# A change to a kernel

A Trainium2 kernel in raw Bass. Each change is traced through the code before it is run; then its result is given, and at the end why.

## The inputs

From the reference program:

~~~python
D_MODEL = 2048
BATCH = 1
SEQ = 512
DEPTH = 1
GRID_W = 64
CTX_LEN = 256
D_FOURIER = D_MODEL // 4
N_FOURIER_GROUPS = 4
FOURIER_GROUP = D_FOURIER // N_FOURIER_GROUPS
D_CONV = D_MODEL // 4
CONV_WIDTH = 31
CONV_PAD = CONV_WIDTH // 2
N_ATT_HEADS = 8
ATT_QK_DIM = 64
ATT_V_DIM = 2 * ATT_QK_DIM
D_ATT = N_ATT_HEADS * ATT_V_DIM
D_MIX = D_FOURIER + D_CONV + D_ATT
QK_COLS = N_ATT_HEADS * 2 * ATT_QK_DIM
ATT_SCALE = 1.0 / math.sqrt(ATT_QK_DIM)
Q_BLOCK = 128
ROPE_BASE = 10000.0
ROPE_PAIRS_PER_AXIS = ATT_QK_DIM // 4
OFF_CONV = D_FOURIER
OFF_Q = OFF_CONV + 2 * D_CONV
OFF_K = OFF_Q + QK_COLS
OFF_V = OFF_K + QK_COLS
D_IN_PROJ = OFF_V + D_ATT
N_GROUPS = 4
EXPERTS_PER_GROUP = 8
N_EXPERTS = N_GROUPS * EXPERTS_PER_GROUP
TOP_K = 2
D_EXPERT = D_MODEL // 4
MOE_BLOCK = 128
N_MOD = 6
LN_EPS = 1e-6
ALPHA = (2.0 * DEPTH) ** 0.25
BETA = (8.0 * DEPTH) ** -0.25
kernel_name = "hybrid_fourier_conv_diffattn_hmoe_dit"
~~~

The reference program's inputs, by name, type and shape:

~~~text
x: float32 [1, 512, 2048]
c: float32 [1, 2048]
ctx: float32 [1, 256, 2048]
c_ctx: float32 [2048]
w_mod: float32 [1, 2048, 12288]
b_mod: float32 [1, 12288]
w_in: float32 [1, 2048, 4608]
b_in: float32 [1, 4608]
w_fourier: float32 [1, 512, 512]
conv_w: float32 [1, 31, 512]
conv_b: float32 [1, 512]
conv_ln_g: float32 [1, 512]
conv_ln_b: float32 [1, 512]
w_pw: float32 [1, 512, 512]
lam_q1: float32 [1, 64]
lam_k1: float32 [1, 64]
lam_q2: float32 [1, 64]
lam_k2: float32 [1, 64]
subln_g: float32 [1, 128]
w_out: float32 [1, 2048, 2048]
ln_a_g: float32 [1, 2048]
ln_a_b: float32 [1, 2048]
w_rg: float32 [1, 2048, 4]
b_rg: float32 [1, 4]
w_re: float32 [1, 2048, 32]
b_re: float32 [1, 32]
w_gate: float32 [1, 32, 2048, 512]
w_up: float32 [1, 32, 2048, 512]
w_down: float32 [1, 32, 512, 2048]
ln_f_g: float32 [1, 2048]
ln_f_b: float32 [1, 2048]
~~~

## The kernel

This version passes the check below. Parts that the changes do not touch are left out, as marked.

~~~python
import math
from contextlib import ExitStack
import concourse.bass as bass
from concourse import mybir
F32, I32 = mybir.dt.float32, mybir.dt.int32
ALU = mybir.AluOpType
ACT = mybir.ActivationFunctionType
AX = mybir.AxisListType
P = 128
D = 2048
KD = D // P
S = 512
C = 256
TS, TC = S // P, C // P
NT = S + C
HEADS, DQ = 8, 64
NF, NCV = 4, 4
CW = 31
# ... lines 19 to 21 left out
N_MODT = 96
N_MOD01 = 2 * KD
NE, NG, EG = 32, 4, 8
DE = 512
KE = DE // P
B = 64
NB = 48
EPS = 1e-6
ALPHA = 2.0 ** 0.25
# ... lines 31 to 36 stand in the diff
               ("iota", NB), ("first", EG), ("val", 2 * TS)):
    CONST[_n] = (_at, _at + _w)
    _at += _w
# ... lines 40 to 46 stand in the diff
N_PARAM = _at
def build(nc, consts, dfts, params, x, ctx_in, w_mod, w_in, b_v, w_fourier, w_pw, w_out, ln_a, ln_f,
          w_r, w_gate, w_up, w_down, out):
    stack = ExitStack()
    with stack:
        arena = stack.enter_context(nc.sbuf_tensor("arena", [P, 207 * 256], F32))
        def at(kb, *shape):
            lo = int(kb * 256)
            n = math.prod(shape)
            v = arena[:, lo:lo + n]
            if len(shape) == 2:
                v = v.rearrange("p (a b) -> p a b", b=shape[1])
            if len(shape) == 3:
                v = v.rearrange("p (a b c) -> p a b c", b=shape[1], c=shape[2])
# ... lines 61 to 69 stand in the diff
        par = lambda n: P_[:, PARAM[n][0]:PARAM[n][1]]
        base = 193 + (N_CONST + N_PARAM) / 256
        mods = at(base, N_MODT, 2)
# ... lines 73 to 80 stand in the diff
        rstd = at(base + 12 / 256, 6, 1)
        half = at(base + 18 / 256, 8)
# ... lines 83 to 97 stand in the diff
        dft_s = at(120, TS, 2, S)
# ... lines 99 to 107 left out
        sig = at(168, NCV, S)
# ... lines 109 to 117 stand in the diff
        zT = at(96, 2, S)
        XH = at(100, TS, D)
# ... lines 120 to 152 left out
        slots_i = at(rt + 18, NB).bitcast(I32)
        gidx_i = at(rt + 18.5, NB).bitcast(I32)
# ... lines 155 to 170 stand in the diff
        params_in = sem("params_in")
        x_in = [sem(f"x_in{t}") for t in range(6)]
# ... lines 173 to 183 stand in the diff
        wf_in = sem("wf_in")
# ... lines 185 to 204 left out
        act_chain = sem("act_chain")
        dve_chain = sem("dve_chain")
        pool_chain = sem("pool_chain")
# ... lines 208 to 217 stand in the diff
        lam_exp = sem("lam_exp")
# ... lines 219 to 242 left out
        rows_out = sem("rows_out")
# ... lines 244 to 253 left out
        slots_scattered = sem("slots_scattered")
# ... lines 255 to 275 stand in the diff
        scattered = sem("scattered")
        y_in = [sem(f"y_in{t}") for t in range(TS)]
# ... lines 278 to 280 left out
        w0_done = sem("w0_done")
        fin_need = sem("fin_need")
        fin_rstd = sem("fin_rstd")
        fin_ready = sem("fin_ready")
# ... lines 285 to 292 stand in the diff
        @block.sync
        def _(sp):
            sp.dma_start(P_, params).then_inc(params_in, 16)
            sp.dma_start(K_, consts).then_inc(consts_in, 16)
            for t in range(TS):
# ... lines 298 to 311 stand in the diff
                        src = w_in[bass.ds(j * 2 + s // 3, 1), :, :]
                    else:
                        src = w_mod[bass.ds(j * 4 + (N_MOD01 + s - 1 - s // 3), 1), :, :]
# ... lines 315 to 321 left out
            sp.dma_start(wr.rearrange("p k n -> p (k n)"), w_r).then_inc(wr_in, 16)
# ... lines 323 to 325 left out
            sp.wait_ge(att_done, HEADS)
            sp.dma_start(Z, x.rearrange("(t p) d -> p t d", p=P)).then_inc(xres_in, 16)
            for n in range(2):
                sp.dma_start(lna_b[:, n, :], ln_a[n:n + 1, :].to_broadcast([P, D])).then_inc(lna_in, 16)
            for m in range(6, KD):
# ... lines 331 to 359 stand in the diff
                sp.wait_ge(fin_ready, t + 1)
                sp.dma_start(out[t * P:(t + 1) * P, :], X1[:, t, :]).then_inc(out_done, 16)
# ... lines 362 to 383 stand in the diff
                    if n >= 4:
                        pe.wait_ge(xt_evac, n - 3)
                    for i, t in enumerate(tiles):
                        if k == 0:
                            pe.wait_ge(xn_ready, t + 1)
# ... lines 389 to 397 stand in the diff
                        mm = nc.tensor.matmul(bank[2 + b][:, 0:C], ring[:, s, k, :], hT[:, k, S:NT],
# ... lines 399 to 410 stand in the diff
                                          start=True, stop=True)
                mm.then_inc(done, 1)
# ... lines 413 to 460 left out
            pe.wait_ge(csilu_done, NCV)
            for m in range(NCV):
                if m >= 2:
                    pe.wait_ge(pw_evac, m - 1)
                for k in range(NCV):
                    mm = nc.tensor.matmul(bank[6 + m % 2][:, :], wpw[:, k, m * P:(m + 1) * P], conv[:, k, :],
                                          start=(k == 0), stop=(k == NCV - 1))
# ... lines 468 to 490 stand in the diff
                if s < ATT_STEPS:
                    h, qb = divmod(s, TS)
# ... lines 493 to 576 left out
# ... lines 577 to 626 stand in the diff
            mm.then_inc(g5_out, 1)
        @block.scalar
        def _(act):
            n_chain = [0]
            def after(ins):
# ... lines 632 to 656 stand in the diff
                    act.wait_ge(xt_out, n + 1)
                    w = C if part else S
                    nc.scalar.activation(hT[:, k, part * S:part * S + w], bank[n % 4][:, 0:w], ACT.Identity,
                                         bias=mods[:, k, part:part + 1], scale=mods[:, KD + k, part:part + 1]).then_inc(xt_evac, 1)
# ... lines 661 to 672 stand in the diff
                    for u in range(2):
                        done_tile(j, u)
                        bias = b_in[:, bass.ds(j * 2 + u, 1)]
# ... lines 676 to 678 left out
                        elif kind == "a":
                            if u == 0:
                                act.wait_ge(glu_zero, 1)
                            o = nc.scalar.activation(glu[:, bass.ds(i, 1), PAD:PAD + S].rearrange("p o n -> p (o n)"), bank[u][:, :], ACT.Identity, bias=bias)
# ... lines 683 to 691 stand in the diff
                    act.wait_ge(f_out, nf + 1)
                    nc.scalar.copy(ab[:, t, 2 * h:2 * h + 2, :], bank[6 + nf % 2][:, :].rearrange("p (g n) -> p g n", g=2)).then_inc(f_evac, 1)
                    nf += 1
            for g in range(NF):
                act.wait_ge(f_out, nf + 1)
                nc.scalar.copy(yT[:, g, :], bank[6 + nf % 2][:, :]).then_inc(f_evac, 1)
                nf += 1
            for m in range(NF):
                act.wait_ge(f_out, nf + 1)
                nc.scalar.copy(mixT[:, m, :], bank[6 + nf % 2][:, :]).then_inc(f_evac, 1)
                nf += 1
            def rope_source(j0, count, scale, bias_all, bias_at, ctx_too):
                with act.Fori(j0, j0 + count) as j:
                    for u in range(2):
# ... lines 706 to 708 left out
                        act.wait_ge(raw_free, j * 2 + (u + 1 - 2 * FAG_IT))
                        main = nc.scalar.activation(rope_raw[:, u, :], bank[u][:, :], ACT.Identity, bias=bias, scale=scale)
                        main.then_inc(rope_raw_done, 1)
                        if ctx_too:
                            nc.scalar.activation(KT[:, bass.ds(i, 1), S:NT].rearrange("p o n -> p (o n)"), bank[2 + u][:, 0:C],
                                                 ACT.Identity, bias=bias).then_inc(ctx_keys_done, 1)
                            act.wait_ge(ctx_keys_done, i + 1)
                        act.wait_ge(rope_raw_done, j * 2 + (u + 1 - 2 * FAG_IT))
                        act.sem_inc(tile_bank_free, 1)
# ... lines 718 to 726 stand in the diff
            for k in range(NCV):
                act.wait_ge(cnorm_done, k + 1)
                nc.scalar.activation(conv[:, k, :], conv[:, k, :], ACT.Silu, bias=par("cln_b")[:, k:k + 1],
                                     scale=par("cln_g")[:, k:k + 1]).then_inc(csilu_done, 1)
            for m in range(NCV):
# ... lines 732 to 743 stand in the diff
# ... lines 744 to 751 left out
                if 1 <= s <= ATT_STEPS:
# ... lines 753 to 757 left out
                    nc.scalar.copy(AT[:, h % 2, 0:4, qb * P:(qb + 1) * P], bank[4][:, :].rearrange("p (k n) -> p k n", n=P)).then_inc(at_evac, 1)
                    act.wait_ge(at_out, 2 * u + 2)
                    nc.scalar.copy(AT[:, h % 2, 4:6, qb * P:(qb + 1) * P], bank[5][:, 0:C].rearrange("p (k n) -> p k n", n=P)).then_inc(at_evac, 1)
                h = head_at(s, 3)
                if h is not None:
                    act.wait_ge(o_copied, h + 1)
# ... lines 764 to 775 stand in the diff
                                     scale=mods[:, 4 * KD + k, 0:1]).then_inc(h_evac, 1)
# ... lines 777 to 780 left out
# ... lines 781 to 799 stand in the diff
            n_chain = [0]
            def after(ins):
                n_chain[0] += 1
                ins.then_inc(dve_chain, 1)
                dve.wait_ge(dve_chain, n_chain[0])
# ... lines 805 to 825 left out
                        o = v.tensor_scalar(conv[:, k, :], glu[:, k, 0:S], cw[:, k, 0:1], par("conv_b")[:, k:k + 1], ALU.mult, ALU.add)
# ... lines 827 to 987 left out
# ... lines 988 to 1021 stand in the diff
                after(v.scalar_tensor_tensor(y0, X1[:, t, :], ALPHA, y0, ALU.mult, ALU.add))
                full_stats(t, y0)
# ... lines 1024 to 1027 left out
                v.tensor_tensor(X1[:, t, :], y0, lnf_b[:, 1, :], ALU.add).then_inc(fin_ready, 1)
        @block.gpsimd
        def _(pool):
            gp = nc.gpsimd
            gp.memset(fill_i[0:B, :], EMPTY).then_inc(fill_ready, 1)
            pool.wait_ge(fill_ready, 1)
            pool.dma_start(slot_dram.rearrange("(p n) o -> p (n o)", n=NB), fill_i[0:B, :]).then_inc(fill_done, 16)
            gp.memset(glu, 0.0).then_inc(glu_zero, 1)
# ... lines 1036 to 1043 stand in the diff
            pool.dma_start(wf, w_fourier.rearrange("(k p) n -> p k n", p=P)).then_inc(wf_in, 16)
            pool.wait_ge(f_out, 8 + NF)
            pool.dma_start(wpw, w_pw.rearrange("(k p) n -> p k n", p=P)).then_inc(wpw_in, 16)
            def rotate(i0, dst, width_at):
                with pool.Fori(0, QK_IT) as i:
                    for u in range(2):
                        pool.wait_ge(raw_ready, i * 2 + (i0 + u + 1))
                        o = dst[:, bass.ds(i * 2 + u, 1), 0:S].rearrange("p o n -> p (o n)")
                        gp.tensor_tensor(rope_raw[:, u, :], rope_raw[:, u, :], cst("cos"), ALU.mult).then_inc(rot, 1)
# ... lines 1053 to 1063 stand in the diff
                root(rstd[:, n // 2, :], z_rstd_need, 6 + n + 1, z_rstd_ready)
            pool.wait_ge(addr_ready, 1)
            for k in range(2):
                for t in range(TS):
                    c = k * TS + t
                    pool.indirect_dma_start(slot_dram, bass.IndirectOffsetOnAxis(ap=addri[:, c:c + 1], axis=0),
                                            vali[:, c:c + 1], None).then_inc(slots_scattered, 16)
# ... lines 1071 to 1098 stand in the diff
                root(rstd[:, t, :], fin_need, t + 1, fin_rstd)
def kernel(**inputs):
# ... lines 1101 to 1127 left out
    def lay(name, v):
# ... lines 1129 to 1135 stand in the diff
    lay("conv_b", cols(f["conv_b"][0]))
# ... lines 1137 to 1140 left out
    lay("b_r", np.broadcast_to(np.concatenate([f["b_rg"][0], f["b_re"][0]])[None, :], (P, NG + NE)))
# ... lines 1142 to 1148 stand in the diff
        "w_gate": f["w_gate"][0], "w_up": f["w_up"][0], "w_down": f["w_down"][0],
# ... lines 1150 to 1157 left out
~~~

## The check

Each version is built for the chip and then run in the instruction-level simulator with its race detector on. The run must end, and the outputs must be finite and agree with the reference within bounds. A version can fail by a data race, a semaphore race, a deadlock, NaN or inf, wrong values, a read of memory that it has not written, or a refusal by the build. The simulator fills memory that was never written with NaN and refuses most reads of bytes that still belong to an earlier tile.

## Change 1, to the kernel above

~~~diff
--- before.py
+++ after.py
@@ -31,6 +31,7 @@
 LAM_INIT = 0.8 - 0.6 * math.exp(0.0)
 ATT_SCALE = 1.0 / math.sqrt(DQ)
 EMPTY = 8192
+CB = 32
 CONST = {}
 _at = 0
 for _n, _w in (("ident", P), ("ones", P), ("upper", P), ("cos", S), ("sin", S), ("dftc", 2 * P),
@@ -40,7 +41,7 @@
 N_CONST = _at
 PARAM = {}
 _at = 0
-for _n, _w in (("c", 2 * KD), ("b_in", 28), ("b_mod", N_MODT), ("conv_w", NCV * CW), ("conv_b", NCV),
+for _n, _w in (("c", KD * CB), ("b_in", 28), ("b_mod", N_MODT), ("conv_w", NCV * CW), ("conv_b", NCV),
                ("cln_g", NCV), ("cln_b", NCV), ("subln", 1), ("lam", 4), ("b_r", NG + NE)):
     PARAM[_n] = (_at, _at + _w)
     _at += _w
@@ -61,9 +62,9 @@
             return v
         sem = lambda name: stack.enter_context(nc.semaphore(name))
         bank = [stack.enter_context(nc.psum_tensor(f"bank{i}", [P, 512], F32)) for i in range(8)]
-        row_dram = nc.dram_tensor("normed_rows", (S, D), F32, kind="Internal").ap()
+        row_dram = nc.dram_tensor("normed_rows", (2 * S, D // 2), F32, kind="Internal").ap()
         slot_dram = nc.dram_tensor("slot_table", (B * NB, 1), I32, kind="Internal").ap()
-        y_dram = nc.dram_tensor("expert_rows", (2 * S, D), F32, kind="Internal").ap()
+        y_dram = nc.dram_tensor("expert_rows", (4 * S, D // 2), F32, kind="Internal").ap()
         K_ = at(193, N_CONST)
         cst = lambda n: K_[:, CONST[n][0]:CONST[n][1]]
         P_ = at(193 + N_CONST / 256, N_PARAM)
@@ -73,8 +74,7 @@
         base += N_MODT * 2 / 256
         wr = at(base, KD, NG + NE)
         base += KD * (NG + NE) / 256
-        silu_c = at(base, KD, 2)
-        base += KD * 2 / 256
+        cond = par("c").rearrange("p (k n) -> p k n", n=CB)
         stats = at(base, 6, 4, 6)
         base += 144 / 256
         mv = at(base, 6, 2)
@@ -83,15 +83,13 @@
         qb8 = at(base + 26 / 256, 8)
         lamt = at(base + 34 / 256, 8)
         g08 = at(base + 42 / 256, 1)
-        nmax = at(base + 43 / 256, 64, 1)
-        zsum = at(base + 107 / 256, 64, 1)
-        rz = at(base + 171 / 256, 64, 1)
-        wtok = at(base + 235 / 256, TS, 2)
-        assert base + 243 / 256 <= 207
+        wtok = at(base + 43 / 256, TS, 2)
+        assert base + 51 / 256 <= 207
         ident, ones, upper = cst("ident"), cst("ones"), cst("upper")
         fill_i = at(144, NB).bitcast(I32)
         hT = at(0, KD, NT)
         ring = at(48, 6, KD, P)
+        ring_row = at(48, 6, D)
         xn = at(96, 6, D)
         uT = at(96, NF, S)
         ab = at(104, TS, NF, 2 * P)
@@ -109,9 +107,11 @@
         glu = at(176, NCV, UW)
         conv = at(176 + NCV * UW / 256, NCV, S)
         bv_b = at(176, HEADS * P)
+        mod_row = [at(kb, S) for kb in (158, 156, 158, 102, 182, 184)]
         AT = at(0, 2, 6, S)
         E = at(24, 2, 2, NT)
         o_sq, o_var = at(36, S), at(38, TS)
+        nmax, zsum, rz = at(41, 64, 1), at(41.25, 64, 1), at(41.5, 64, 1)
         zpart = at(40, 128, 1)
         Z = at(0, TS, D)
         lna_b = at(32, 2, D)
@@ -155,16 +155,18 @@
         cnti = at(rt + 19.5, NE).bitcast(I32)
         OFF_E, OFF_C, OFF_J = 2, 2 + NE, 2 + 2 * NE
         X1 = at(160, TS, D)
-        W = at(0, 12, 4 * DE)
-        xg = at(96, D)
-        xgT = at(104, KD, B)
-        sil = at(108, KE, B)
-        actT = at(109, KE, B)
-        yeT = at(110, KD, B)
-        ye = at(114, D)
-        igat = at(122, 1).bitcast(I32)
-        isca = at(122.25, 1).bitcast(I32)
-        Y = at(0, TS, 2 * D)
+        H2 = D // 2
+        WGU = at(0, 4, 2, 4 * DE)
+        WD = at(64, KE, D)
+        xg = at(96, H2)
+        xgT = at(100, KD, B)
+        gu = at(104, DE)
+        sil = at(106, KE, B)
+        actT = at(107, KE, B)
+        ye = at(108, H2)
+        igat = at(112, 1).bitcast(I32)
+        isca = at(112.25, 1).bitcast(I32)
+        Y = at(0, TS, 2, D)
         lnf_b = at(64, 2, D)
         g5 = at(80, D)
         consts_in = sem("consts_in")
@@ -173,11 +175,14 @@
         wr_in = sem("wr_in")
         ring_full = [sem(f"ring_full{s}") for s in range(6)]
         ring_used = [sem(f"ring_used{s}") for s in range(6)]
-        mod_bank_free = sem("mod_bank_free")
+        mod_out = sem("mod_out")
+        mod_row_ready = sem("mod_row_ready")
+        mod_turned = sem("mod_turned")
+        mod_col_ready = sem("mod_col_ready")
+        mod_biased = sem("mod_biased")
         tile_bank_free = sem("tile_bank_free")
         silu_ready = sem("silu_ready")
         xn_ready = sem("xn_ready")
-        mod1_ready = sem("mod1_ready")
         xt_out = sem("xt_out")
         xt_evac = sem("xt_evac")
         dft_in = sem("dft_in")
@@ -208,10 +213,10 @@
         rope_raw_done = sem("rope_raw_done")
         ctx_keys_done = sem("ctx_keys_done")
         rot = sem("rot")
+        mod_one = sem("mod_one")
         conv_step = sem("conv_step")
         dve_max = sem("dve_max")
-        yeb_half = sem("yeb_half")
-        pe_step = sem("pe_step")
+        ye_free = sem("ye_free")
         pool_step = sem("pool_step")
         v_tile_out = sem("v_tile_out")
         lam_out = sem("lam_out")
@@ -255,21 +260,17 @@
         slots_in = sem("slots_in")
         table_ready = sem("table_ready")
         gidx_ready = sem("gidx_ready")
-        w_full = [sem(f"w_full{c}") for c in range(12)]
-        w_used = [sem(f"w_used{c}") for c in range(12)]
+        w_full = [sem(f"w_full{c}") for c in range(8)]
+        w_used = [sem(f"w_used{c}") for c in range(8)]
         idx_ready = sem("idx_ready")
         gathered = sem("gathered")
         xg_turned = sem("xg_turned")
         xg_scaled = sem("xg_scaled")
         xgT_ready = sem("xgT_ready")
-        gate_out = sem("gate_out")
-        up_out = sem("up_out")
+        gu_ready = sem("gu_ready")
+        gu_turned = sem("gu_turned")
         silu_done = sem("silu_done")
         act_ready = sem("act_ready")
-        down_out = sem("down_out")
-        yeT_a = sem("yeT_a")
-        yeT_b = sem("yeT_b")
-        ye_out = sem("ye_out")
         ye_a = sem("ye_a")
         ye_b = sem("ye_b")
         isca_ready = sem("isca_ready")
@@ -285,8 +286,7 @@
         out_done = sem("out_done")
         FAG_IT, QK_IT = 6, 4
         MOD_IT = FAG_IT + 2 * QK_IT
-        S1_IT, S1_TAIL = N_MOD01 // 6, N_MOD01 % 6
-        filled = lambda s: S1_IT + (s < S1_TAIL)
+        filled = lambda s: (N_MOD01 - s + 5) // 6
         ATT_STEPS = 32
         head_at = lambda s, lag: (s - lag) // 4 if s >= lag and (s - lag) % 4 == 3 and (s - lag) // 4 < HEADS else None
         block = stack.enter_context(nc.Block())
@@ -298,14 +298,15 @@
                 sp.dma_start(xn[:, t, :], x[t * P:(t + 1) * P, :]).then_inc(x_in[t], 16)
             for t in range(TC):
                 sp.dma_start(xn[:, TS + t, :], ctx_in[t * P:(t + 1) * P, :]).then_inc(x_in[TS + t], 16)
+            for s in range(6):
+                sp.sem_inc(ring_used[s], 1)
+            for c in range(8):
+                sp.sem_inc(w_used[c], 1)
             def load(s, src, n):
-                sp.wait_ge(ring_used[s], n - 1)
+                sp.wait_ge(ring_used[s], n)
                 sp.dma_start(ring[:, s, :, :], src).then_inc(ring_full[s], 16)
-            with sp.Fori(0, S1_IT) as i:
-                for s in range(6):
-                    load(s, w_mod[bass.ds(i * 6 + s, 1), :, :].rearrange("o p n -> p (o n)"), i + 1)
-            for s in range(S1_TAIL):
-                load(s, w_mod[S1_IT * 6 + s], filled(s))
+            for n in range(N_MOD01):
+                load(n % 6, w_mod[n], n // 6 + 1)
             with sp.Fori(0, MOD_IT) as j:
                 for s in range(6):
                     if s % 3 == 0:
@@ -331,29 +332,30 @@
                 load(m % 6, w_out[m], wo_base[m % 6] + m // 6 + 1)
             for t in range(TS):
                 sp.wait_ge(xh_ready, t + 1)
-                sp.dma_start(row_dram[t * P:(t + 1) * P, :], XH[:, t, :]).then_inc(rows_out, 16)
+                sp.dma_start(row_dram.rearrange("(t p h) d -> t p (h d)", t=TS, h=2)[t], XH[:, t, :]).then_inc(rows_out, 16)
             sp.wait_ge(slots_scattered, 16 * 2 * TS)
-            sp.dma_start(slots_i[0:B, :], slot_dram.rearrange("(p n) o -> p (n o)", n=NB)).then_inc(slots_in, 16)
+            for h in range(2):
+                sp.dma_start(slots_i[h * B:(h + 1) * B, :], slot_dram.rearrange("(p n) o -> p (n o)", n=NB)).then_inc(slots_in, 16)
             sp.wait_ge(table_ready, 1)
             n_exp = sp.value_load(tab[0:1, 0:1], min_val=1, max_val=NE)
             with sp.Fori(0, n_exp) as j:
                 e = sp.value_load(tab[0:1, bass.ds(j + OFF_E, 1)], min_val=0, max_val=NE - 1)
                 before = sp.value_load(tab[0:1, bass.ds(j + OFF_C, 1)], min_val=0, max_val=NB)
-                for c in range(12):
-                    sp.wait_ge(w_used[c], before)
-                    if c < 8:
-                        w = w_gate if c < 4 else w_up
-                        src = w[bass.ds(e, 1), (c % 4) * 4 * P:(c % 4 + 1) * 4 * P, :].rearrange("o (k p) n -> p (o k) n", p=P)
-                        dst = W[:, c, :].rearrange("p (k n) -> p k n", k=4)
+                for c in range(8):
+                    sp.wait_ge(w_used[c], before + 1)
+                    if c < 4:
+                        for n, w in enumerate((w_gate, w_up)):
+                            src = w[bass.ds(e, 1), c * 4 * P:(c + 1) * 4 * P, :].rearrange("o (k p) n -> p (o k) n", p=P)
+                            sp.dma_start(WGU[:, c, n, :].rearrange("p (k n) -> p k n", k=4), src).then_inc(w_full[c], 16)
                     else:
-                        src = w_down[bass.ds(e, 1), (c - 8) * P:(c - 7) * P, :].rearrange("o p n -> p (o n)")
-                        dst = W[:, c, :]
-                    sp.dma_start(dst, src).then_inc(w_full[c], 16)
+                        src = w_down[bass.ds(e, 1), (c - 4) * P:(c - 3) * P, :].rearrange("o p n -> p (o n)")
+                        sp.dma_start(WD[:, c - 4, :], src).then_inc(w_full[c], 16)
             n_blk = sp.value_load(tab[0:1, 1:2], min_val=1, max_val=NB - 1)
             sp.wait_ge(scattered, n_blk * 16)
-            yv = y_dram.rearrange("(t p k) d -> t p (k d)", p=P, k=2)
-            for t in range(TS):
-                sp.dma_start(Y[:, t, :], yv[t]).then_inc(y_in[t], 16)
+            yv = y_dram.rearrange("(h t p k) d -> t p h k d", h=2, p=P, k=2)
+            for t in range(TS):
+                for h in range(2):
+                    sp.dma_start(Y[:, t, :, h * H2:(h + 1) * H2], yv[t, :, h]).then_inc(y_in[t], 16)
             for n in range(2):
                 sp.dma_start(lnf_b[:, n, :], ln_f[n:n + 1, :].to_broadcast([P, D])).then_inc(lnf_in, 16)
             for t in range(TS):
@@ -362,22 +364,32 @@
             sp.wait_ge(out_done, 16 * TS)
         @block.tensor
         def _(pe):
-            def mod_tile(s, n, b, free):
-                pe.wait_ge(ring_full[s], n * 16)
-                pe.wait_ge(mod_bank_free, free)
-                for k in range(KD):
-                    mm = nc.tensor.matmul(bank[4 + b][:, 0:2], ring[:, s, k, :], silu_c[:, k, :],
-                                          start=(k == 0), stop=(k == KD - 1))
+            taken = [0] * 6
+            def take(s):
+                taken[s] += 1
+                pe.wait_ge(ring_full[s], 16 * taken[s])
+            def mod_tile(s, n):
+                i, k = divmod(n, KD)
+                if k == 0 and i >= 2:
+                    pe.wait_ge(mod_col_ready, i - 1)
+                take(s)
+                for q in range(4):
+                    mm = nc.tensor.matmul(bank[4 + i % 2][32 * q:32 * q + 32, :], cond[:, k, :], ring_row[:, s, q * S:(q + 1) * S],
+                                          start=(k == 0), stop=(k == KD - 1), tile_position=(0, 32 * q))
                 mm.then_inc(ring_used[s], 1)
+            def mod_turn(i):
+                pe.wait_ge(mod_row_ready, i + 1)
+                for q in range(4):
+                    mm = nc.tensor.transpose(bank[4 + i % 2][:, q * P:(q + 1) * P], mod_row[i][:, q * P:(q + 1) * P], ident)
+                mm.then_inc(mod_turned, 1)
             pe.wait_ge(consts_in, 16)
             pe.wait_ge(silu_ready, 1)
-            with pe.Fori(0, S1_IT) as i:
-                for s in range(6):
-                    mod_tile(s, i + 1, s % 2, i * 6 + s + 1)
-            for s in range(S1_TAIL):
-                mod_tile(s, filled(s), s % 2, S1_IT * 6 + s + 1)
+            for n in range(N_MOD01):
+                mod_tile(n % 6, n)
             pe.wait_ge(lam_prod, 1)
             nc.tensor.matmul(bank[7][:, 0:2], ones[0:DQ, :], lamt[0:DQ, 0:2], start=True, stop=True).then_inc(lam_out, 1)
+            mod_turn(0)
+            mod_turn(1)
             for k in range(KD):
                 for part, tiles in enumerate((range(TS), range(TS, TS + TC))):
                     n = 2 * k + part
@@ -389,9 +401,11 @@
                         mm = nc.tensor.transpose(bank[n % 4][:, i * P:(i + 1) * P], xn[:, t, k * P:(k + 1) * P], ident)
                     mm.then_inc(xt_out, 1)
             pe.wait_ge(xt_evac, 2 * KD)
-            def in_tile(s, n, b, free, with_ctx):
-                pe.wait_ge(ring_full[s], n * 16)
-                pe.wait_ge(tile_bank_free, free)
+            n_in = [0]
+            def in_tile(s, b, with_ctx):
+                take(s)
+                n_in[0] += 1
+                pe.wait_ge(tile_bank_free, n_in[0])
                 for k in range(KD):
                     mm = nc.tensor.matmul(bank[b][:, :], ring[:, s, k, :], hT[:, k, 0:S], start=(k == 0), stop=(k == KD - 1))
                     if with_ctx:
@@ -399,12 +413,13 @@
                                               start=(k == 0), stop=(k == KD - 1))
                 mm.then_inc(ring_used[s], 1)
             def project(j0, count, with_ctx):
-                with pe.Fori(j0, j0 + count) as j:
+                for j in range(j0, j0 + count):
                     for u in range(2):
-                        in_tile(3 * u, j + (filled(3 * u) + 1), u, j * 2 + u + 1, with_ctx)
+                        in_tile(3 * u, u, with_ctx)
                         for q in range(2):
-                            s = 3 * u + 1 + q
-                            mod_tile(s, j + (filled(s) + 1), q, j * 4 + (N_MOD01 + 2 * u + q + 1))
+                            mod_tile(3 * u + 1 + q, N_MOD01 + 4 * j + 2 * u + q)
+                    if j in (5, 11):
+                        mod_turn(2 if j == 5 else 3)
             def spread(b, col, done):
                 for t in range(TS):
                     mm = nc.tensor.matmul(bank[b][:, t * P:(t + 1) * P], col[:, t:t + 1].to_broadcast([P, P]), ident,
@@ -468,23 +483,22 @@
                 mm.then_inc(pw_out, 1)
             project(FAG_IT + QK_IT, QK_IT, True)
             for g in range(2):
-                n_in = 28 + 6 * g
                 for s in range(4):
-                    pe.wait_ge(ring_full[s], 16 * (filled(s) + MOD_IT + g + 1))
+                    take(s)
                 for t in range(TS + TC):
-                    pe.wait_ge(tile_bank_free, n_in + t + 1)
+                    n_in[0] += 1
+                    pe.wait_ge(tile_bank_free, n_in[0])
                     for k in range(KD):
                         mm = nc.tensor.matmul(bank[t % 2][:, :].rearrange("p (s n) -> p s n", n=P), hT[:, k, t * P:(t + 1) * P],
                                               ring[:, 0:4, k, :], start=(k == 0), stop=(k == KD - 1))
                     mm.then_inc(v_tile_out, 1)
+                pe.wait_ge(v_tile_out, 6 * (g + 1))
                 for s in range(4):
-                    if s == 0:
-                        pe.wait_ge(v_tile_out, 6 * (g + 1))
                     pe.sem_inc(ring_used[s], 1)
                 for q in range(4):
-                    s = 4 + q % 2
-                    mod_tile(s, filled(s) + MOD_IT + 2 * g + q // 2 + 1, q % 2, N_MOD01 + 4 * MOD_IT + 4 * g + q + 1)
-            pe.wait_ge(mod_bank_free, N_MODT + 2)
+                    mod_tile(4 + q % 2, N_MOD01 + 4 * MOD_IT + 4 * g + q)
+            mod_turn(4)
+            mod_turn(5)
             pe.wait_ge(raw_free, 2 * HEADS + 2)
             pe.wait_ge(tile_bank_free, 28 + 12 + 2)
             for s in range(ATT_STEPS + 6):
@@ -577,50 +591,40 @@
             mm.then_inc(rank_out, 1)
             pe.wait_ge(table_ready, 1)
             n_blk = pe.value_load(tab[0:1, 1:2], min_val=1, max_val=NB - 1)
+            def turn_rows(n):
+                pe.wait_ge(gathered, n * 16 + 16)
+                for k in range(KD // 2):
+                    mm = nc.tensor.transpose(bank[k // 4][:, (k % 4) * P:(k % 4 + 1) * P], xg[:, k * P:(k + 1) * P], ident)
+                mm.then_inc(xg_turned, 1)
+            turn_rows(0)
             with pe.Fori(0, n_blk) as g:
                 j = pe.value_load(tab[0:1, bass.ds(g + OFF_J, 1)], min_val=0, max_val=NE - 1)
-                pe.wait_ge(gathered, g * 16 + 16)
-                pe.wait_ge(ye_b, g)
-                pe.sem_inc(pe_step, 1)
-                for k in range(KD):
-                    mm = nc.tensor.transpose(bank[k // 8][:, (k % 8) * B:(k % 8 + 1) * B], xg[0:B, k * P:(k + 1) * P], ident[0:B, 0:B])
-                mm.then_inc(xg_turned, 1)
                 pe.wait_ge(xgT_ready, g + 1)
-                for half_, bk, done in ((0, 2, gate_out), (1, 3, up_out)):
-                    for c in range(4):
-                        pe.wait_ge(w_full[4 * half_ + c], j * 16 + 16)
-                        w = W[:, 4 * half_ + c, :].rearrange("p (k n) -> p k n", k=4)
-                        for kk in range(4):
-                            k = 4 * c + kk
-                            for m in range(KE):
-                                mm = nc.tensor.matmul(bank[bk][:, m * B:(m + 1) * B], w[:, kk, m * P:(m + 1) * P], xgT[:, k, :],
-                                                      start=(k == 0 and m == 0), stop=(k == KD - 1), skip_group_check=True)
-                        if c < 3:
-                            mm.then_inc(w_used[4 * half_ + c], 1)
-                    mm.then_inc(done, 1)
-                    pe.wait_ge(done, g + 1)
-                    pe.sem_inc(w_used[4 * half_ + 3], 1)
+                for c in range(4):
+                    pe.wait_ge(w_full[c], j * 32 + 32)
+                    for kk in range(4):
+                        k = 4 * c + kk
+                        for n in range(2):
+                            mm = nc.tensor.matmul(bank[2][n * B:(n + 1) * B, :], xgT[:, k, :], WGU[:, c, n, kk * DE:(kk + 1) * DE],
+                                                  start=(k == 0), stop=(k == KD - 1), tile_position=(0, n * B))
+                    mm.then_inc(w_used[c], 1)
+                turn_rows(g + 1)
+                pe.wait_ge(gu_ready, g + 1)
+                for m in range(KE):
+                    mm = nc.tensor.transpose(bank[3][:, m * P:(m + 1) * P], gu[:, m * P:(m + 1) * P], ident)
+                mm.then_inc(gu_turned, 1)
                 pe.wait_ge(act_ready, g + 1)
-                for c in range(4):
-                    pe.wait_ge(w_full[8 + c], j * 16 + 16)
-                    for m in range(KD):
-                        mm = nc.tensor.matmul(bank[4 + m // 8][:, (m % 8) * B:(m % 8 + 1) * B], W[:, 8 + c, m * P:(m + 1) * P],
-                                              actT[:, c, :], start=(c == 0 and m % 8 == 0), stop=(c == KE - 1), skip_group_check=True)
-                    if c < 3:
-                        mm.then_inc(w_used[8 + c], 1)
-                mm.then_inc(down_out, 1)
-                pe.wait_ge(down_out, g + 1)
-                pe.sem_inc(w_used[11], 1)
-                pe.wait_ge(yeT_a, g + 1)
-                pe.wait_ge(yeT_b, g + 1)
-                pe.sem_inc(pe_step, 1)
-                for k in range(KD):
-                    bk = (6, 7, 0, 1)[k // 4]
-                    mm = nc.tensor.transpose(bank[bk][0:B, (k % 4) * P:(k % 4 + 1) * P], yeT[:, k, :], ident)
-                    if k % 8 == 7:
-                        mm.then_inc(ye_out, 1)
+                for c in range(KE):
+                    pe.wait_ge(w_full[4 + c], j * 16 + 16)
+                    for n in range(4):
+                        h, b = n % 2, n // 2
+                        mm = nc.tensor.matmul(bank[4 + b][h * B:(h + 1) * B, :], actT[:, c, :],
+                                              WD[:, c, (2 * h + b) * S:(2 * h + b + 1) * S],
+                                              start=(c == 0), stop=(c == KE - 1), tile_position=(0, h * B))
+                    mm.then_inc(w_used[4 + c], 1)
             pe.wait_ge(ye_a, n_blk)
             pe.wait_ge(ye_b, n_blk)
+            pe.wait_ge(xgT_ready, n_blk + 1)
             for k in range(KD):
                 mm = nc.tensor.matmul(bank[k // 4][:, (k % 4) * P:(k % 4 + 1) * P], mods[:, 5 * KD + k, 0:1].to_broadcast([P, P]),
                                       ident, start=True, stop=True)
@@ -632,25 +636,24 @@
                 n_chain[0] += 1
                 ins.then_inc(act_chain, 1)
                 act.wait_ge(act_chain, n_chain[0])
-            act.sem_inc(mod_bank_free, 2)
             act.sem_inc(tile_bank_free, 2)
             act.wait_ge(params_in, 16)
-            nc.scalar.activation(silu_c, par("c").rearrange("p (k n) -> p k n", n=2), ACT.Silu).then_inc(silu_ready, 1)
-            def mod_evac(s, n, b, t):
-                act.wait_ge(ring_used[s], n)
-                bias = par("b_mod")[:, t:t + 1] if isinstance(t, int) else par("b_mod")[:, bass.ds(t, 1)]
-                dst = mods[:, t, :] if isinstance(t, int) else mods[:, bass.ds(t, 1), :].rearrange("p o n -> p (o n)")
-                return nc.scalar.activation(dst, bank[4 + b][:, 0:2], ACT.Identity, bias=bias).then_inc(mod_bank_free, 1)
-            with act.Fori(0, S1_IT) as i:
-                for s in range(6):
-                    mod_evac(s, i + 1, s % 2, i * 6 + s)
-            for s in range(S1_TAIL):
-                mod_evac(s, filled(s), s % 2, S1_IT * 6 + s)
-            act.wait_ge(mod_bank_free, N_MOD01 + 2)
+            nc.scalar.activation(cond, cond, ACT.Silu).then_inc(silu_ready, 1)
+            ring_need = lambda s, n: act.wait_ge(ring_used[s], n + 1)
+            def mod_row_out(i, s, n):
+                ring_need(s, n)
+                nc.scalar.copy(mod_row[i], bank[4 + i % 2][:, :]).then_inc(mod_row_ready, 1)
+            def mod_cols_out(i):
+                act.wait_ge(mod_turned, i + 1)
+                nc.scalar.copy(mods[:, i * KD:(i + 1) * KD, :].rearrange("p (q c) l -> p c q l", c=4),
+                               bank[4 + i % 2][:, :].rearrange("p (c q r) -> p c q r", c=4, q=4)[:, :, :, 0:2]).then_inc(mod_col_ready, 1)
+            mod_row_out(0, (KD - 1) % 6, (KD - 1) // 6 + 1)
+            mod_row_out(1, (N_MOD01 - 1) % 6, (N_MOD01 - 1) // 6 + 1)
+            mod_cols_out(0)
+            mod_cols_out(1)
             act.wait_ge(lam_out, 1)
             nc.scalar.activation(lamt[:, 2:4], bank[7][:, 0:2], ACT.Exp).then_inc(lam_exp, 1)
-            nc.scalar.activation(mods[:, KD:2 * KD, :], mods[:, KD:2 * KD, :], ACT.Copy, bias=1.0).then_inc(mod1_ready, 1)
-            act.wait_ge(mod1_ready, 1)
+            act.wait_ge(mod_biased, 2)
             for k in range(KD):
                 for part in range(2):
                     n = 2 * k + part
@@ -661,12 +664,8 @@
             act.wait_ge(xt_evac, 2 * KD)
             nc.scalar.mul(qb8, par("b_in")[:, 12:20], ATT_SCALE).then_inc(silu_ready, 1)
             act.wait_ge(silu_ready, 2)
-            def mod_pair(j, u):
-                for q in range(2):
-                    s = 3 * u + 1 + q
-                    mod_evac(s, j + (filled(s) + 1), q, j * 4 + (N_MOD01 + 2 * u + q))
             def done_tile(j, u):
-                act.wait_ge(ring_used[3 * u], j + (filled(3 * u) + 1))
+                act.wait_ge(ring_used[3 * u], j + (filled(3 * u) + 2))
             b_in = par("b_in")
             for j0, kind in ((0, "f"), (2, "a"), (4, "g")):
                 with act.Fori(j0, j0 + 2) as j:
@@ -683,9 +682,11 @@
                         else:
                             o = nc.scalar.activation(sig[:, bass.ds(i, 1), :].rearrange("p o n -> p (o n)"), bank[u][:, :], ACT.Sigmoid, bias=bias)
                         o.then_inc(tile_bank_free, 1)
-                        mod_pair(j, u)
                 act.wait_ge(tile_bank_free, 2 + 2 * (j0 + 2))
+                if kind == "a":
+                    mod_row_out(2, 5, filled(5) + 4)
                 {"f": lambda: act.sem_inc(f_evac, NF), "a": lambda: act.sem_inc(a_ready, 1), "g": lambda: act.sem_inc(sig_ready, 1)}[kind]()
+            mod_cols_out(2)
             nf = 0
             for t in range(TS):
                 for h in range(2):
@@ -718,9 +719,9 @@
                         for q in range(4):
                             o = nc.scalar.copy(rope_swap[32 * q:32 * q + 32, u, :], rope_raw[32 * (q ^ 1):32 * (q ^ 1) + 32, u, :])
                         o.then_inc(raw_ready, 1)
-                        mod_pair(j, u)
             act.sem_inc(raw_free, 2)
             rope_source(FAG_IT, QK_IT, ATT_SCALE, qb8, 0, False)
+            mod_row_out(3, 5, filled(5) + 8)
             for k in range(NCV):
                 act.wait_ge(cmean_done, k + 1)
                 nc.scalar.activation(sig[:, k, :], conv[:, k, :], ACT.Square).then_inc(csq_ready, 1)
@@ -732,12 +733,11 @@
                 act.wait_ge(pw_out, m + 1)
                 nc.scalar.copy(mixT[:, NCV + m, :], bank[6 + m % 2][:, :]).then_inc(pw_evac, 1)
             rope_source(FAG_IT + QK_IT, QK_IT, 1.0, b_in, 20, True)
-            for g in range(2):
-                for q in range(4):
-                    s = 4 + q % 2
-                    mod_evac(s, filled(s) + MOD_IT + 2 * g + q // 2 + 1, q % 2, N_MOD01 + 4 * MOD_IT + 4 * g + q)
-            act.wait_ge(mod_bank_free, N_MODT + 2)
-            nc.scalar.activation(mods[:, 4 * KD:5 * KD, :], mods[:, 4 * KD:5 * KD, :], ACT.Copy, bias=1.0).then_inc(mod1_ready, 1)
+            mod_cols_out(3)
+            mod_row_out(4, 5, filled(5) + 12)
+            mod_row_out(5, 5, filled(5) + MOD_IT + 4)
+            mod_cols_out(4)
+            mod_cols_out(5)
             for s in range(ATT_STEPS + 6):
                 if s < ATT_STEPS:
                     for m in range(2):
@@ -764,12 +764,13 @@
                     if h >= 1:
                         act.wait_ge(oss_out, h)
                     nc.scalar.activation(o_sq, mixT[:, 8 + h, :], ACT.Square).then_inc(o_squared, 1)
+            act.wait_ge(mod_biased, 3)
             for m in range(KD):
-                act.wait_ge(ring_used[m % 6], filled(m % 6) + MOD_IT + (2 if m % 6 < 4 else 4) + m // 6 + 1)
+                act.wait_ge(ring_used[m % 6], filled(m % 6) + MOD_IT + (2 if m % 6 < 4 else 4) + m // 6 + 2)
                 if m >= 2:
                     act.wait_ge(zt_out, m - 1)
                 nc.scalar.activation(zT[:, m % 2, :], bank[m % 2][:, :], ACT.Copy, scale=mods[:, 2 * KD + m, 0:1]).then_inc(zt_ready, 1)
-            act.wait_ge(mod1_ready, 2)
+            act.wait_ge(mod_biased, 6)
             for k in range(KD):
                 act.wait_ge(h_out, k + 1)
                 nc.scalar.activation(h2[:, k % 2, :], bank[k % 2][:, :], ACT.Identity, bias=mods[:, 3 * KD + k, 0:1],
@@ -781,19 +782,16 @@
             act.wait_ge(table_ready, 1)
             n_blk = act.value_load(tab[0:1, 1:2], min_val=1, max_val=NB - 1)
             with act.Fori(0, n_blk) as g:
-                act.wait_ge(gate_out, g + 1)
-                act.wait_ge(act_ready, g)
-                nc.scalar.activation(sil, bank[2][:, 0:KE * B].rearrange("p (k n) -> p k n", n=B), ACT.Silu).then_inc(silu_done, 1)
-                act.wait_ge(down_out, g + 1)
-                act.wait_ge(ye_out, g * 2)
-                nc.scalar.copy(yeT[:, 0:8, :], bank[4][:, :].rearrange("p (k n) -> p k n", n=B)).then_inc(yeT_a, 1)
-                act.wait_ge(ye_out, g * 2 + 1)
-                act.wait_ge(scattered, g * 16)
-                nc.scalar.copy(ye[0:B, 0:S], bank[6][0:B, :]).then_inc(act_chain, 1)
-                nc.scalar.copy(ye[0:B, S:2 * S], bank[7][0:B, :]).then_inc(ye_a, 1)
-            for t in range(TS):
-                act.wait_ge(y_in[t], 16)
-                nc.scalar.activation(Y[:, t, 0:D], Y[:, t, 0:D], ACT.Copy, scale=wtok[:, t, 0:1]).then_inc(w0_done, 1)
+                act.wait_ge(w_used[3], g + 2)
+                nc.scalar.copy(gu, bank[2][:, :]).then_inc(gu_ready, 1)
+                act.wait_ge(gu_turned, g + 1)
+                nc.scalar.activation(sil, bank[3][:, :].rearrange("p (k h n) -> p k h n", h=2, n=B)[:, :, 0, :], ACT.Silu).then_inc(silu_done, 1)
+                act.wait_ge(w_used[7], g + 2)
+                act.wait_ge(ye_free, g + 1)
+                nc.scalar.copy(ye[:, 0:S], bank[4][:, :]).then_inc(ye_a, 1)
+            for t in range(TS):
+                act.wait_ge(y_in[t], 32)
+                nc.scalar.activation(Y[:, t, 0, :], Y[:, t, 0, :], ACT.Copy, scale=wtok[:, t, 0:1]).then_inc(w0_done, 1)
         @block.vector
         def _(dve):
             v = nc.vector
@@ -988,34 +986,38 @@
             v.tensor_copy(tab[0:1, OFF_C:OFF_C + NE], clist[0:1])
             after(v.tensor_copy(tab[0:1, OFF_J:OFF_J + NB], jlist[0:1]))
             dve.sem_inc(table_ready, 1)
-            dve.wait_ge(slots_in, 16)
-            v.tensor_single_scalar(gidx_i[0:B], slots_i[0:B], 1, ALU.logical_shift_right).then_inc(gidx_ready, 1)
+            dve.wait_ge(slots_in, 32)
+            after(v.tensor_single_scalar(gidx_i, slots_i, 1, ALU.logical_shift_right))
+            after(v.tensor_single_scalar(gidx_i, gidx_i, 1, ALU.logical_shift_left))
+            after(v.tensor_single_scalar(gidx_i[B:P], gidx_i[B:P], 1, ALU.add))
+            v.tensor_single_scalar(slots_i[B:P], slots_i[B:P], 2 * S, ALU.add).then_inc(gidx_ready, 1)
             n_blk = dve.value_load(tab[0:1, 1:2], min_val=1, max_val=NB - 1)
+            halves = lambda ap: ap.rearrange("p (h k) o -> p h k o", h=2)
             sc4 = mods[:, 4 * KD:5 * KD, 0:1]
             sh3 = mods[:, 3 * KD:4 * KD, 0:1]
+            def modulate(n):
+                dve.wait_ge(xg_turned, n + 1)
+                for b in range(2):
+                    src = bank[b][:, :].rearrange("p (k h n) -> p h k n", h=2, n=B)
+                    dst = xgT.rearrange("p (h k) n -> p h k n", h=2)[:, :, 4 * b:4 * b + 4, :]
+                    sc = halves(sc4)[:, :, 4 * b:4 * b + 4, :].to_broadcast([P, 2, 4, B])
+                    v.tensor_tensor(dst, src, sc, ALU.mult).then_inc(xg_scaled, 1)
+                dve.wait_ge(xg_scaled, n * 2 + 2)
+                v.tensor_tensor(xgT, xgT, bc(sh3, P, KD, B), ALU.add).then_inc(xgT_ready, 1)
+            modulate(0)
             with dve.Fori(0, n_blk) as g:
-                dve.wait_ge(xg_turned, g + 1)
-                for hf in range(2):
-                    o = v.tensor_tensor(xgT[:, 8 * hf:8 * hf + 8, :], bank[hf][:, :].rearrange("p (k n) -> p k n", n=B),
-                                        bc(sc4[:, 8 * hf:8 * hf + 8, :], P, 8, B), ALU.mult)
-                    o.then_inc(xg_scaled, 1)
-                dve.wait_ge(xg_scaled, g * 2 + 2)
-                v.tensor_tensor(xgT, xgT, bc(sh3, P, KD, B), ALU.add).then_inc(xgT_ready, 1)
-                dve.wait_ge(up_out, g + 1)
                 dve.wait_ge(silu_done, g + 1)
-                v.tensor_tensor(actT, bank[3][:, 0:KE * B].rearrange("p (k n) -> p k n", n=B), sil, ALU.mult).then_inc(act_ready, 1)
-                dve.wait_ge(down_out, g + 1)
-                v.tensor_copy(yeT[:, 8:16, :], bank[5][:, :].rearrange("p (k n) -> p k n", n=B)).then_inc(yeT_b, 1)
-                dve.wait_ge(ye_out, g * 2 + 2)
-                dve.wait_ge(scattered, g * 16)
-                v.tensor_copy(ye[0:B, 2 * S:3 * S], bank[0][0:B, :]).then_inc(yeb_half, 1)
-                v.tensor_copy(ye[0:B, 3 * S:4 * S], bank[1][0:B, :]).then_inc(ye_b, 1)
+                v.tensor_tensor(actT, bank[3][:, :].rearrange("p (k h n) -> p k h n", h=2, n=B)[:, :, 1, :], sil, ALU.mult).then_inc(act_ready, 1)
+                modulate(g + 1)
+                dve.wait_ge(w_used[7], g + 2)
+                dve.wait_ge(ye_free, g + 1)
+                v.tensor_copy(ye[:, S:2 * S], bank[5][:, :]).then_inc(ye_b, 1)
             dve.wait_ge(g5_out, 1)
             for q in range(4):
                 o = v.tensor_copy(g5[:, q * S:(q + 1) * S], bank[q][:, :])
             after(o)
             for t in range(TS):
-                y0, y1 = Y[:, t, 0:D], Y[:, t, D:2 * D]
+                y0, y1 = Y[:, t, 0, :], Y[:, t, 1, :]
                 dve.wait_ge(w0_done, t + 1)
                 after(v.scalar_tensor_tensor(y0, y1, wtok[:, t, 1:2], y0, ALU.mult, ALU.add))
                 after(v.tensor_tensor(y0, y0, g5, ALU.mult))
@@ -1036,8 +1038,20 @@
             def root(ap, need, n, ready):
                 pool.wait_ge(need, n)
                 gp.tensor_tensor(ap, ap, half[:, 0:1].to_broadcast([P, ap.shape[1]]), ALU.pow).then_inc(ready, 1)
+            def mod_bias(i):
+                m_i = mods[:, i * KD:(i + 1) * KD, :]
+                pool.wait_ge(mod_col_ready, i + 1)
+                b = par("b_mod")[:, i * KD:(i + 1) * KD].rearrange("p (k o) -> p k o", o=1).to_broadcast([P, KD, 2])
+                if i in (1, 4):
+                    gp.tensor_tensor(m_i, m_i, b, ALU.add).then_inc(mod_one, 1)
+                    pool.wait_ge(mod_one, 1 if i == 1 else 2)
+                    gp.tensor_scalar_add(m_i, m_i, 1.0).then_inc(mod_biased, 1)
+                else:
+                    gp.tensor_tensor(m_i, m_i, b, ALU.add).then_inc(mod_biased, 1)
             for t in range(TS + TC):
                 root(rstd[:, t, :], z_rstd_need, t + 1, z_rstd_ready)
+            mod_bias(0)
+            mod_bias(1)
             pool.wait_ge(xt_out, 2 * KD)
             pool.wait_ge(fill_done, 16)
             pool.dma_start(dft_s.rearrange("p t r n -> p (t r n)"), dfts).then_inc(dft_in, 16)
@@ -1053,11 +1067,14 @@
                         gp.tensor_tensor(rope_swap[:, u, :], rope_swap[:, u, :], cst("sin"), ALU.mult).then_inc(rot, 1)
                         pool.wait_ge(rot, i * 4 + (2 * i0 + 2 * u + 2))
                         gp.tensor_tensor(o, rope_raw[:, u, :], rope_swap[:, u, :], ALU.add).then_inc(raw_free, 1)
+            mod_bias(2)
             rotate(0, QT, 0)
             root(crstd, cvar_done, 1, crstd_ready)
             pool.wait_ge(pw_out, NCV)
             pool.dma_start(bv_b, b_v.to_broadcast([P, HEADS * P])).then_inc(bv_in, 16)
             rotate(HEADS, KT, 0)
+            for i in range(3, 6):
+                mod_bias(i)
             for h in range(HEADS):
                 root(o_var, ovar_done, h + 1, orstd_ready)
             for n in range(2 * TS):
@@ -1071,28 +1088,30 @@
             pool.wait_ge(gidx_ready, 1)
             pool.wait_ge(rows_out, 16 * TS)
             gp.memset(xg, 0.0).then_inc(idx_ready, 1)
-            gp.tensor_copy(igat[0:B], gidx_i[0:B, 0:1]).then_inc(idx_ready, 1)
+            gp.tensor_copy(igat, gidx_i[:, 0:1]).then_inc(idx_ready, 1)
             pool.wait_ge(idx_ready, 2)
             def gather():
-                pool.indirect_dma_start(xg[0:B, :], None, row_dram, bass.IndirectOffsetOnAxis(ap=igat[0:B], axis=0),
-                                        bounds_check=S - 1, oob_is_err=False).then_inc(gathered, 16)
+                pool.indirect_dma_start(xg, None, row_dram, bass.IndirectOffsetOnAxis(ap=igat, axis=0),
+                                        bounds_check=2 * S - 1, oob_is_err=False).then_inc(gathered, 16)
             gather()
+            pool.sem_inc(ye_free, 1)
             n_blk = pool.value_load(tab[0:1, 1:2], min_val=1, max_val=NB - 1)
             with pool.Fori(0, n_blk) as g:
                 pool.wait_ge(xg_turned, g + 1)
                 pool.wait_ge(gathered, g * 16 + 16)
-                gp.tensor_copy(igat[0:B], gidx_i[0:B, bass.ds(g + 1, 1)]).then_inc(idx_ready, 1)
+                gp.tensor_copy(igat, gidx_i[:, bass.ds(g + 1, 1)]).then_inc(idx_ready, 1)
                 pool.wait_ge(idx_ready, g + 3)
                 pool.sem_inc(pool_step, 1)
                 gather()
-                pool.wait_ge(scattered, g * 16)
-                gp.tensor_copy(isca[0:B], slots_i[0:B, bass.ds(g, 1)]).then_inc(isca_ready, 1)
+                gp.tensor_copy(isca, slots_i[:, bass.ds(g, 1)]).then_inc(isca_ready, 1)
                 pool.wait_ge(isca_ready, g + 1)
                 pool.wait_ge(ye_a, g + 1)
                 pool.wait_ge(ye_b, g + 1)
                 pool.sem_inc(pool_step, 1)
-                pool.indirect_dma_start(y_dram, bass.IndirectOffsetOnAxis(ap=isca[0:B], axis=0), ye[0:B, :], None,
-                                        bounds_check=2 * S - 1, oob_is_err=False).then_inc(scattered, 16)
+                pool.indirect_dma_start(y_dram, bass.IndirectOffsetOnAxis(ap=isca, axis=0), ye, None,
+                                        bounds_check=4 * S - 1, oob_is_err=False).then_inc(scattered, 16)
+                pool.wait_ge(scattered, g * 16 + 16)
+                pool.sem_inc(ye_free, 1)
             pool.wait_ge(gathered, n_blk * 16 + 16)
             pool.wait_ge(scattered, n_blk * 16)
             for t in range(TS):
@@ -1129,7 +1148,7 @@
         lo, hi = PARAM[name]
         params[:v.shape[0], lo:hi] = v
     cols = lambda v: v.reshape(-1, P).T
-    lay("c", np.stack([f["c"][0].reshape(KD, P).T, f["c_ctx"].reshape(KD, P).T], 2).reshape(P, 2 * KD))
+    lay("c", np.tile(np.stack([f["c"][0].reshape(KD, P).T, f["c_ctx"].reshape(KD, P).T], 2), (1, 1, CB // 2)).reshape(P, KD * CB))
     lay("b_in", cols(f["b_in"][0, :28 * P]))
     lay("b_mod", cols(f["b_mod"][0]))
     lay("conv_w", f["conv_w"][0].reshape(CW, NCV, P).transpose(2, 1, 0).reshape(P, NCV * CW))
@@ -1142,7 +1161,7 @@
     tiled = lambda w: np.ascontiguousarray(w.reshape(KD, P, -1, P).transpose(2, 1, 0, 3).reshape(-1, P, KD * P))
     arrays = {
         "consts": consts, "dfts": dfts, "params": params, "x": f["x"][0], "ctx_in": f["ctx"][0],
-        "w_mod": tiled(f["w_mod"][0]), "w_in": tiled(f["w_in"][0]), "b_v": f["b_in"][:, 28 * P:],
+        "w_mod": f["w_mod"][0].reshape(KD, P, 6, D).transpose(2, 0, 1, 3).reshape(N_MODT, P, D), "w_in": tiled(f["w_in"][0]), "b_v": f["b_in"][:, 28 * P:],
         "w_fourier": f["w_fourier"][0], "w_pw": f["w_pw"][0], "w_out": tiled(f["w_out"][0]),
         "ln_a": np.concatenate([f["ln_a_g"], f["ln_a_b"]], 0), "ln_f": np.concatenate([f["ln_f_g"], f["ln_f_b"]], 0),
         "w_r": np.concatenate([f["w_rg"][0], f["w_re"][0]], 1).reshape(KD, P, NG + NE).transpose(1, 0, 2).reshape(P, -1),
~~~

### Trace

1. Hunks in order.
   - `CB`, `PARAM["c"]` grow to 16*32 = 512 words.
   - `row_dram` and `y_dram` become half rows.
   - `cond` replaces `silu_c`, and `nmax/zsum/rz` move to 41 KiB.
   - `ring_row`, `mod_row` (158, 156, 158, 102, 182, 184), `WGU`, `WD`, `xg`, `gu`, `ye` and `Y` are new layouts.
   - New semaphores: `mod_out`, `mod_row_ready`, `mod_turned`, `mod_col_ready`, `mod_biased`, `mod_one`, `ye_free`, `gu_ready`, `gu_turned`; `w_full/w_used` shrink to 8.
   - SP primes `ring_used` and `w_used` by 1; stage-1 loads are unrolled; rows and expert weights load in halves.
   - PE: `mod_tile` accumulates rows in banks 4/5, `mod_turn` transposes, `project` is unrolled, and the expert loop is column tiled.
   - ACT: `mod_row_out` and `mod_cols_out` replace the pairwise evacuations; the expert loop is new.
   - DVE: indices for two halves, `modulate`, new `ye` copy. Pool: `mod_bias`, 128-row gather and scatter.
   - Host: `c` tiled, `w_mod` reordered.

2. Space. Constants: 3*128 + 1024 + 256 + 48 + 8 + 8 = 1728 words. Parameters: 512 + 28 + 96 + 124 + 4 + 4 + 4 + 1 + 4 + 36 = 813. With `mods` 192, `wr` 576, `stats` 144 and the 51-word tail: 3504 words, or 14016 bytes, against 14*1024 = 14336. The assert holds.

3. Modulation operands. `cond[:, k, :]` is [128, 32], the moving row is [128, 512], and the output is `bank[4 + i % 2][32 * q:32 * q + 32, :]` with `tile_position=(0, 32 * q)`. Does the first matmul of q=1 clear q=0's bits? The Trainium skill's PSUM page limits the zero region to the bank times the quadrants written. The four quadrants differ, so the groups are independent. After `mod_turn`, column c*128 + 32q + r holds D block 4q + c. The evacuation maps `(q c)` to `c q`, and r = 0, 1 are `c` and `c_ctx`. Host `w_mod` gives tile n = 16*i + k as [P, D], which matches `divmod(n, KD)`.

4. Stage 1 counts. `ring_used[s]` starts at 1, and load n waits for n. For i=0 the last tile is n=15, slot 3, third use. `ring_need(3, 3)` waits for 4 = 1 + 3. For i=1, n=31 uses slot 1 a sixth time, and the wait is 7 = 1 + 6. PE then waits for `mod_row_ready` 1 and 2 and transposes; ACT waits for `mod_turned` 1 and 2 and raises `mod_col_ready` to 2. Pool raises `mod_biased` to 2, which ACT waits for before using `mods`. Can the primed 1 be confused with PE's increments? PE's increment follows `ring_full`, which follows SP's load, which follows SP's own increment. Ordered.

5. Projection on PE. `mod_tile` has `if k == 0 and i >= 2: pe.wait_ge(mod_col_ready, i - 1)`. Tile number is 32 + 4j + 2u + q.
   - j=0: n=32, i=2, waits for 1. Present from stage 1.
   - j=4: n=48, i=3, waits for 2. Present.
   - j=5 end: `mod_turn(2)` needs `mod_row_ready` 3. ACT issues `mod_row_out(2, 5, filled(5) + 4)` after the "a" loop, j=2..3. `filled(5)` = 32//6 = 5, so the wait is 10, and slot 5 reaches 1 + 5 + 4 = 10 after j=3. Fine.
   - j=8: n=64, i=4, waits for 3. ACT issues `mod_cols_out(2)` after the "g" loop ends at j=5 and before the Q rope. Fine.
   - j=11 end: `mod_turn(3)` needs `mod_row_ready` 4 from `mod_row_out(3, 5, filled(5) + 8)`, wait value 14 = 1 + 5 + 8 after j=7. It follows the Q rope. Fine.
   - j=12: u=0, q=0 gives n = 32 + 48 = 80, `divmod(80, 16)` = (5, 0), so PE waits for `mod_col_ready` 4.

6. Who supplies the fourth `mod_col_ready`? Only `mod_cols_out` increments it, once per call, so value 4 is `mod_cols_out(3)`. ACT's order is: `rope_source(FAG_IT, QK_IT, ...)`, `mod_row_out(3, ...)`, the convolution norm, the pointwise copies, `rope_source(FAG_IT + QK_IT, QK_IT, 1.0, b_in, 20, True)`, then `mod_cols_out(3)`. The K rope runs `act.Fori(10, 14)`, so ACT must finish j=12 and j=13, both u, first.

7. Can ACT finish those without PE? At j=12, u=0, the main tile in slot 0 was issued before `mod_tile(1, 80)`, so ACT can evacuate bank 0. At j=12, u=1, bank 1 is filled by `in_tile(3, 1, True)`, which PE issues only after the mod tiles n=80 and 81. The completion signal of that tile is `mm.then_inc(ring_used[s], 1)` on slot 3; `done_tile` waits for `ring_used[3]` to reach 12 + `filled(3)` + 2 = 12 + 5 + 2 = 19. Before that tile the count is 1 + 5 + 12 = 18. Lines 706 to 708, at the top of the rope body, are left out. `in_tile` raises no other semaphore, so whichever wait protects the read of `bank[u]` needs that same tile. ACT is therefore held at j=12, u=1.

8. Is there an escape? PE is in order and stands at `pe.wait_ge(mod_col_ready, 4)` with the count at 3. Pool's next `mod_bias(3)` also waits for `mod_col_ready` 4, after `rotate(HEADS, KT, 0)`, which itself needs ACT's `raw_ready` for j=12 and 13. SP can only prefetch ring slots. DVE does not increment `mod_col_ready` in any changed line, and the semaphore is new, so no unchanged line can. The cycle closes: PE at n=80 waits on ACT's `mod_cols_out(3)`; ACT waits on PE's slot-3 tile of j=12. It does not depend on timing.

9. Earlier memory hazards. `mod_row[3]` at 102 to 104 overlaps `uT`'s last quarter. ACT writes it after its Fourier copies, whose `f_out` waits cover PE's reads of `uT`. `mod_row[0..2]` at 156 to 160 meet buffers whose placement lines (99 to 107) are left out, so that cannot be settled. Banks 4 and 5 are turned only after `mod_row_ready`.

10. Expert loop, briefly. `w_full[c]` counts 32 per expert for c<4, two copies each; `w_used[c]` reaches g + 2 after block g. Gathers number n_blk + 1, matching `turn_rows(g + 1)`; index column n_blk is at most 47. Row 2*token + h matches `row_dram`, and slot + 1024*h matches `yv`. EMPTY gives 8192 or more, beyond both bounds. Bank 2 is reused after `gu_ready`, bank 3 after `act_ready`, and banks 4 and 5 after later ACT and DVE work. These close, but the run does not get that far.

11. Weighing. The certain fault is the circular wait at j=12 of the K projection. The left-out placements are only a possible earlier fault. The forecast is a hang before attention begins, with PE on `mod_col_ready` and ACT on the slot-3 tile.

Verdict before the run: it deadlocks (chance of passing: 3 in 100).

### Result

The version deadlocked.

~~~text
DeadlockException: Deadlock detected!
simulate(): machine quiescent with 7 timeline(s) still parked — deadlock:
  Core 0: PE waits for ACT, ACT waits for PE.
  The program has branches, so an instruction said to be still to come may never run.
  Core 0: PE is stuck at I-1614 (EventSemaphore, just before kernel.py:377): mod_col_ready (Sem124) is 3 and must be >= 4. ACT I-3761 (TensorCopy, kernel.py:648) would add 1, but comes 13 instructions after I-3731, where ACT is stuck; 2 more instructions would add to it.
  Core 0: ACT is stuck at I-3731 (RegisterAlu, just before kernel.py:711): ring_used3 (Sem118) is 18 and must be >= 19. PE I-1657 (Matmult, kernel.py:412) would add 1, but comes 41 instructions after I-1614, where PE is stuck; 6 more instructions would add to it.
  Core 0: DVE is stuck at I-4660 (EventSemaphore, just before kernel.py:844): raw_free (Sem152) is 15 and must be >= 18. PL I-5841 (TensorTensor, kernel.py:1069) adds 1 on each pass of its loop, and PL is stuck in that loop at I-5853; 1 more instruction would add to it.
  Core 0: SP is stuck at I-6031 (FusedRegOps, just before kernel.py:307): ring_used1 (Sem116) is 19 and must be >= 20. PE I-1618 (Matmult, kernel.py:377) would add 1, but comes 4 instructions after I-1614, where PE is stuck; 6 more instructions would add to it.
  Core 0: PL is stuck at I-5853 (TensorTensor, kernel.py:1066): raw_ready (Sem151) is 13 and must be >= 14. ACT I-3726 (TensorCopy, kernel.py:720) adds 1 on each pass of its loop, and ACT is stuck in that loop at I-3731; 1 more instruction would add to it.
~~~

## Trying a fix

Steps 5 to 8 of the trace found this fault: PE holds at `mod_col_ready` 3 of 4, ACT at `ring_used3` 18 of 19. `mod_turn(3)` and `mod_cols_out(3)` must both precede the K projection; moving only the latter leaves ACT waiting on j=11's turn.

~~~diff
--- before.py
+++ after.py
@@ -419,6 +419,6 @@
                         for q in range(2):
                             mod_tile(3 * u + 1 + q, N_MOD01 + 4 * j + 2 * u + q)
-                    if j in (5, 11):
-                        mod_turn(2 if j == 5 else 3)
+                    if j == 5:
+                        mod_turn(2)
             def spread(b, col, done):
                 for t in range(TS):
@@ -482,4 +482,5 @@
                                           start=(k == 0), stop=(k == NCV - 1))
                 mm.then_inc(pw_out, 1)
+            mod_turn(3)
             project(FAG_IT + QK_IT, QK_IT, True)
             for g in range(2):
@@ -733,6 +734,6 @@
                 act.wait_ge(pw_out, m + 1)
                 nc.scalar.copy(mixT[:, NCV + m, :], bank[6 + m % 2][:, :]).then_inc(pw_evac, 1)
+            mod_cols_out(3)
             rope_source(FAG_IT + QK_IT, QK_IT, 1.0, b_in, 20, True)
-            mod_cols_out(3)
             mod_row_out(4, 5, filled(5) + 12)
             mod_row_out(5, 5, filled(5) + MOD_IT + 4)
~~~

`mod_row_out(3)` needs only tiles through j=7, so PE can turn that row before j=10 and ACT can raise `mod_col_ready` to 4 before the K rope. Group 4 sits in bank 4, so the turn in bank 5 leaves it alone, and counts keep their order. The risks were hidden so far: overlaps of `mod_row` with left-out placements, the reuse of banks 4 and 5 in attention, and the untested expert loop. Passing is more likely than not. Chance of passing: 66 in 100.

The patched version passed the check.

The patched version passed, so the cycle is gone and no hidden fault stopped the run; it was not run on a chip. The patch cures the fault. It gives up doing the fourth turn after j=11. "Must both precede the K projection" is too strong: splitting the K rope after j=11, with `mod_cols_out(3)` between the parts, also breaks the cycle by the printed order (not run; lines 706 to 708, at the top of the rope body, are left out, so whether a split needs a change there cannot be seen). No hunk ran alone.

## Why change 1 failed

Each engine meets its waits in program order, so two engines must not each wait for an increment that stands behind the other's wait. Here PE waits before tile n=80 for the increment of `mod_cols_out(3)`, and ACT, before it gets there, waits for the slot-3 tile of j=12, which PE issues only after n=80. The order of the code decides this, not timing. Before the change, `mod_pair(j, u)` emptied the modulation banks inside each ACT loop, in step with PE. The hang guide in the Trainium skill names unsatisfiable semaphore waits as a cause of hangs, so a chip would hang too.

The trace in hindsight. The forecast was right, and steps 5 to 8 decided it; their numbers recount.

Step 1 is wrong in a detail that the forecast does not use: the expert weights do not load in halves. Each expert still takes twelve copies of the same size as before; the gate and up copies now share four semaphores in pairs.

Step 7 reasoned around lines 706 to 708, which are left out; the message confirms the wait it inferred. Step 9 left the placement of `mod_row[0..2]` open because lines 99 to 107 are left out. The repair leaves those addresses alone, and the patched version passed. The expert loop of step 10 was not reached in the failing run; its lines are unchanged in the patched version. The trace named no certain second fault.

To carry over. When one engine waits for an increment from another, go through the waits that the other engine meets before it gives that increment. None of them may need, directly or through a further engine, anything that the first engine issues after its own wait. Where accumulation groups reuse a bank, make this check at the first tile of each group, for the evacuation it waits for and for that evacuation's own input.
